# A change to a kernel

A Trainium2 kernel in raw Bass. Each change is traced through the code before it is run; then its result is given, and at the end why.

## The inputs

From the reference program:

~~~python
D_MODEL = 1024
BATCH = 1
SEQ = 256
DEPTH = 2
HEAD_DIM = 64
MOBA_HEADS = 8
DSA_HEADS = 8
MOBA_BLOCK = 256
MOBA_TOPK = 3
MOBA_QCHUNK = 32
DSA_TOPK = 256
DSA_QBLOCK = 128
IDX_HEADS = 4
IDX_DIM = 64
REL_BUCKETS = 32
REL_MAX_DIST = 1024
MLA_HEADS = 16
MLA_Q_RANK = 384
MLA_KV_RANK = 256
MLA_NOPE = 64
MLA_ROPE = 32
MLA_V = 64
MLA_QK = MLA_NOPE + MLA_ROPE
MLA_QBLOCK = 128
ROPE_BASE = 10000.0
D_FF_DENSE = 2816
N_EXPERTS = 8
TOP_K = 2
D_FF_EXPERT = 3584
EPS = 1e-6
EVEN_IN_SIZES = [MOBA_HEADS * HEAD_DIM] * 3 + [DSA_HEADS * HEAD_DIM] * 3 + [IDX_HEADS * IDX_DIM, IDX_DIM, IDX_HEADS]
D_IN_EVEN = sum(EVEN_IN_SIZES)
ODD_IN_SIZES = [MLA_Q_RANK, MLA_KV_RANK, MLA_ROPE]
D_IN_ODD = sum(ODD_IN_SIZES)
kernel_name = "hybrid_moba_dsa_mla_moe"
_drawn_inputs = setup_inputs
def setup_inputs(seed: int = 0) -> dict:
    key = jax.random.key(seed)
    ks = iter(jax.random.split(key, 40))
    f32 = jnp.float32
    def w(shape, fan_in):
        return jax.random.normal(next(ks), shape, f32) * (fan_in ** -0.5)
    def gain(shape):
        return 1.0 + 0.1 * jax.random.normal(next(ks), shape, f32)
    NE = (DEPTH + 1) // 2
    NO = DEPTH // 2
    return {
        "x": jax.random.normal(next(ks), (BATCH, SEQ, D_MODEL), f32),
        "rel_bias": 0.5 * jax.random.normal(next(ks), (REL_BUCKETS, MOBA_HEADS + DSA_HEADS), f32),
        "mix_norm_e": gain((NE, D_MODEL)),
        "w_in_e": w((NE, D_MODEL, D_IN_EVEN), D_MODEL),
        "moba_q_norm": gain((NE, HEAD_DIM)),
        "moba_k_norm": gain((NE, HEAD_DIM)),
        "dsa_q_norm": gain((NE, HEAD_DIM)),
        "dsa_k_norm": gain((NE, HEAD_DIM)),
        "w_out_e": w((NE, (MOBA_HEADS + DSA_HEADS) * HEAD_DIM, D_MODEL), (MOBA_HEADS + DSA_HEADS) * HEAD_DIM),
        "ffn_norm_e": gain((NE, D_MODEL)),
        "w_gate_e": w((NE, D_MODEL, D_FF_DENSE), D_MODEL),
        "w_up_e": w((NE, D_MODEL, D_FF_DENSE), D_MODEL),
        "w_down_e": w((NE, D_FF_DENSE, D_MODEL), D_FF_DENSE),
        "mix_norm_o": gain((NO, D_MODEL)),
        "w_in_o": w((NO, D_MODEL, D_IN_ODD), D_MODEL),
        "q_a_norm": gain((NO, MLA_Q_RANK)),
        "kv_a_norm": gain((NO, MLA_KV_RANK)),
        "w_uq": w((NO, MLA_Q_RANK, MLA_HEADS * MLA_QK), MLA_Q_RANK),
        "w_ukv": w((NO, MLA_KV_RANK, MLA_HEADS * (MLA_NOPE + MLA_V)), MLA_KV_RANK),
        "mla_q_norm": gain((NO, MLA_QK)),
        "mla_k_norm": gain((NO, MLA_QK)),
        "w_out_o": w((NO, MLA_HEADS * MLA_V, D_MODEL), MLA_HEADS * MLA_V),
        "ffn_norm_o": gain((NO, D_MODEL)),
        "w_router": w((NO, D_MODEL, N_EXPERTS), D_MODEL),
        "b_router": 0.01 * jax.random.normal(next(ks), (NO, N_EXPERTS), f32),
        "w_gate_o": w((NO, N_EXPERTS, D_MODEL, D_FF_EXPERT), D_MODEL),
        "w_up_o": w((NO, N_EXPERTS, D_MODEL, D_FF_EXPERT), D_MODEL),
        "w_down_o": w((NO, N_EXPERTS, D_FF_EXPERT, D_MODEL), D_FF_EXPERT),
    }
def setup_inputs(seed=0):
    import zlib
    import numpy as np
    out = dict(_drawn_inputs(seed))
    spreads = {}
    factors = {}
    for name, (base, spread) in spreads.items():
        noise = np.random.default_rng([zlib.crc32(name.encode()), seed]).standard_normal(out[name].shape)
        drawn = base * np.exp(spread * noise) if base else spread * noise
        out[name] = __import__('jax').numpy.asarray(drawn.astype(out[name].dtype))
    for name, factor in factors.items():
        out[name] = (out[name] * factor).astype(out[name].dtype)
    return out
~~~

## The kernel

This version passes the check below. Parts that the changes do not touch are left out, as marked.

~~~python
import concourse.bass as bass
from concourse import mybir
from contextlib import ExitStack
P = 128
S = 256
TT = S // P
D = 1024
DC = D // P
HD = 64
NH = 16
IDXH = 4
BUCKETS = 32
FFD = 2816
QR, KVR, ROPE = 384, 256, 32
QKD = 96
NE = 8
FFE = 3584
# ... lines 18 to 21 left out
K_ID, K_IOTA, K_TRI, K_ONES = 0, 128, 256, 384
# ... lines 23 to 26 left out
LOG = 384
# ... lines 28 to 31 left out
NT = 512
G_MIX_E, G_FFN_E, G_MIX_O, G_FFN_O, G_QA, G_KVA, G_HEAD, G_MLA, G_ROWS = 0, 8, 16, 24, 32, 35, 37, 41, 43
IDXW = IDXH * HD + HD + IDXH
FF_TILES = -(-FFD // NT)
FE_TILES = FFE // NT
HALF = P // 2
PAIRS = NE // 2
EW = FFE
PAIR_CHUNKS = 48
PHASES = ((False, "g"), (False, "u"), (True, "g"), (True, "u"), (False, "d"), (True, "d"))
SG, SU, DOWN, SMALL_DOWNS = 16, 24, 32, 40
E_PLACES = 11
Q = P // 4
QW = EW // 4
QB = QW // P
L_TILES, S_TILES = 3, 2
# ... lines 48 to 53 stand in the diff
SPARE_PICK_AT = 16
GROUPS = 4
LG0 = 5
GH = NH // GROUPS
def hybrid_trunk(nc, x, rel_bias, mix_norm_e, w_in_e, moba_q_norm, moba_k_norm, dsa_q_norm,
# ... lines 59 to 63 left out
    def rows(w, r0, k, c0, n):
        return w[0][r0:r0 + k * P, c0:c0 + n].rearrange("(k p) n -> p k n", p=P)
    chunks = []
    def plan(aps):
        first = len(chunks)
        chunks.extend(aps)
        return first
    IN_TILES = [(6 * NT, IDXW)] + [(n * NT, NT) for n in range(6)]
    IN_TURN = [0, 1, 2, None, 3, 4, None]
    C_IN = plan([rows(w_in_e, kh * 512, 4, c, n) for c, n in IN_TILES for kh in range(2)])
    C_OUTE = plan([rows(w_out_e, kh * 512, 4, n * NT, NT) for kh in range(2) for n in range(2)])
    FF_W = [min(NT, FFD - j * NT) for j in range(FF_TILES)]
    C_FF = plan([rows((w_gate_e, w_up_e)[u], kh * 512, 4, j * NT, FF_W[j]) for j in range(FF_TILES)
# ... lines 77 to 84 left out
    C_MOE = len(chunks)
    with ExitStack() as ctx:
        sems = {}
        def sem(name):
            if name not in sems:
                sems[name] = ctx.enter_context(nc.semaphore(name))
            return sems[name]
# ... lines 92 to 99 left out
        X = sb("X", [P, TT, D])
        a_hi = sb("a_hi", [P, DC, S], f32r)
        a_hi_at = nc.sbuf_base - 4 * DC * S
# ... lines 103 to 115 left out
        iota = cst[:, K_IOTA:K_IOTA + P]
# ... lines 117 to 120 left out
        def place(at, name, shape, dt=f32):
            n = 1
            for v in shape[1:]:
                n *= v
            assert at + n <= arena_words, (name, at + n)
            return nc.alloc_sbuf_tensor_at(name, shape, dt, offset=base + 4 * at), at + n
        xn, z = place(0, "xn", [P, TT, D])
        v0, _ = place(0, "v0", [P, TT, NH * HD])
# ... lines 129 to 133 left out
        grow, _ = place(z1 - 512, "grow", [G_ROWS, P])
        lg, z2 = place(z1, "lg", [P, 4, LOG])
        pT, _ = place(z2, "pT", [P, 2, LOG])
# ... lines 137 to 145 left out
        lg_last, _ = place(z2, "lg_last", [P, LOG])
        brow, z1 = place(z1, "brow", [16, LOG])
        bias_in, z1 = place(z1, "bias_in", [BUCKETS + 1, LOG + 16])
        z0 = TT * D
        act_hi, z = place(z0, "act_hi", [P, FFD // P, S], f32r)
        act_lo, z = place(z, "act_lo", [P, FFD // P, S], f32r)
        sg, z = place(z, "sg", [P, TT, NT])
        hn, z = place(z, "hn", [P, 2, TT, NT])
        v1, _ = place(0, "v1", [P, TT, NH * 64])
        latn, z = place(z0, "latn", [P, TT, QR + KVR])
        rot, _ = place(z0, "rot", [P, 2, TT * GH * ROPE])
        latT, z = place(z, "latT", [P, 5, S])
        lg1, z1 = place(z0, "lg1", [P, 4, LOG])
# ... lines 159 to 163 left out
        kpj, _ = place(z, "kpj", [P, TT * ROPE])
# ... lines 165 to 168 left out
        EB = FFE // P - DC
        e_hi0, z = place(z0, "e_hi", [P, EB, P], f32r)
        e_lo0, z = place(z, "e_lo", [P, EB, P], f32r)
        y_hi, z = place(z, "y_hi", [P, D], f32r)
        y_lo, z = place(z, "y_lo", [P, D], f32r)
        sge, z = place(z, "sge", [P, 4, NT])
        backT, z = place(z, "backT", [P, S], f32r)
# ... lines 176 to 193 stand in the diff
        PS = ctx.enter_context(nc.psum_tensor("PS", [P, 8, NT], f32))
        bias_dram = nc.dram_tensor("bias_scratch", [16, LOG], f32)
        raw_full = [sem(f"raw_full{i}") for i in range(RAW)]
        ex_full = [sem(f"ex_full{i}") for i in range(E_PLACES)]
        hi_done, lo_done, mm_done = sem("hi_done"), sem("lo_done"), sem("mm_done")
# ... lines 199 to 207 left out
        for c in range(C_MOE):
# ... lines 209 to 213 left out
        def spanned(i):
            return [s for s in range(RAW + STG) if s * CW < (i + 1) * EW and (s + 1) * CW > i * EW]
        FREED = {n: max(freed[s] for s in spanned(i)) for n, i in ((0, 0), (1, 4), (4, 1), (5, 5), (6, 2), (7, 6), (8, 7), (9, 3))}
        def place_of(n):
            return RING[n % E_PLACES]
        def landed(n):
            return ex_full[n % E_PLACES], 16 * (n // E_PLACES + 1)
        def before(n):
            m = n - E_PLACES
# ... lines 223 to 233 stand in the diff
        def e_block(f, low=False):
            if f < EB:
                return (e_lo0 if low else e_hi0)[:, f, :]
            return (a_lo if low else a_hi)[:, f - EB, P:2 * P]
        def e_four(t_tile, b, low=False):
# ... lines 239 to 242 left out
        def turned_blocks(e, T, j):
            f0, n = 16 * T, E_BLOCKS[T]
            return e[:, f0:f0 + 4 * n, j * Q:(j + 1) * Q].rearrange("p (g b) i -> p b g i", b=n)
        def turned_bank(bank, T):
            n = E_BLOCKS[T]
            return PS[:, bank, 0:n * P].rearrange("p (b g i) -> p b g i", b=n, i=Q)
# ... lines 249 to 272 left out
        NQ = NT // 2
        LAST_QUARTERS, ROUTE_BANK = (2, 0), 4
        LAST_TURN = ((7, 0), (3, 0))
        block = ctx.enter_context(nc.Block())
        @block.sync
        def _(sp):
            for c, src in enumerate(chunks):
                if c < 2:
                    cols = slice(c * NT, (c + 1) * NT)
                    sp.dma_start(X[:, :, cols], x[0].rearrange("(t p) d -> p t d", p=P)[:, :, cols])\
                        .then_inc(sem(f"x_in{c}"), 16)
                if c == 2:
                    sp.dma_start(cst[:, P:K_ALL], consts[:, P:K_ALL]).then_inc(sem("cst_in"), 16)
                    sp.dma_start(bias_in[:, 0:LOG], buckets).then_inc(sem("buckets_in"), 16)
                    sp.dma_start(bias_in[0:BUCKETS, LOG:LOG + 16], rel_bias).then_inc(sem("buckets_in"), 16)
                if c >= RAW:
                    sp.wait_ge(mm_done, c - RAW + 1)
# ... lines 290 to 292 left out
            def expert_chunk(p, k, e):
                n = p * PAIR_CHUNKS + k
                at = k % 8
                if n >= E_PLACES:
                    sp.wait_ge(mm_done, C_MOE + before(n) + 1)
                if k >= DOWN:
                    rows_g = w_down_o[0][bass.ds(e, 1), at // 2 * QW:(at // 2 + 1) * QW, :]
# ... lines 300 to 304 left out
                if n == LAST:
                    sp.dma_start(dst[:, :, 0:LAST_AT], src[:, :, 0:LAST_AT]).then_inc(landed(n)[0], 16)
                    sp.dma_start(dst[:, :, LAST_AT:EW], src[:, :, LAST_AT:EW]).then_inc(sem("last_full"), 16)
                else:
                    sp.dma_start(dst, src).then_inc(landed(n)[0], 16)
# ... lines 310 to 314 left out
            for n in range(E_PLACES - 1):
                if n == 2:
                    sp.wait_ge(sem("at_olo"), NH)
                if n in FREED:
                    sp.wait_ge(mm_done, FREED[n])
                expert_chunk(0, n, 0)
            sp.wait_ge(sem("hn_set"), 3)
            sp.wait_ge(mm_done, C_ROUTE + 1)
            for n in range(E_PLACES - 1, SG):
                expert_chunk(0, n, 0)
            sp.wait_ge(sem("order_set"), 1)
# ... lines 326 to 328 left out
            def spare_chunk(i, k, e):
                slot = k % RAW
                sp.wait_ge(mm_done, M_SPARE + k - RAW + 1 + i * SPARE_CHUNKS)
# ... lines 332 to 334 left out
                elif k < SPARE_DOWN:
                    w = (w_gate_o, w_up_o)[k // 2 % 2]
                    src = w[0][bass.ds(e, 1), (k % 2) * 512:(k % 2) * 512 + 512, FFE - NT:FFE]
# ... lines 338 to 344 left out
                sp.dma_start(raw[:, slot, :].rearrange("p (k n) -> p k n", k=src.shape[1]), src)\
                    .then_inc(raw_full[slot], 16)
            sp.wait_ge(sem("need_set"), 1)
            most = sp.value_load(need[0:1, SPARES:SPARES + 1], min_val=-S, max_val=S)
            with sp.If(most > 0):
                sp.wait_ge(sem("moe_add"), 8 * PAIRS)
                with sp.Fori(0, SPARES) as e:
                    tokens = sp.value_load(need[0:1, bass.ds(e, 1)], min_val=-S, max_val=S)
                    with sp.If(tokens > 0):
                        expert = sp.value_load(order[0:1, bass.ds(e, 1)], min_val=0, max_val=NE - 1)
                        for k in range(SPARE_CHUNKS):
                            spare_chunk(e, k, expert)
                    with sp.Else():
                        sp.wait_ge(mm_done, M_SPARE + e * SPARE_CHUNKS)
# ... lines 359 to 368 stand in the diff
            nsplit = [0]
            def split(c):
                assert nsplit[0] == c
                nsplit[0] += 1
# ... lines 373 to 378 left out
                nc.scalar.activation(w_r[:, hi_slot(c), 0:n], raw[:, c % RAW, 0:n], ACT.Copy).then_inc(hi_done, 1)
# ... lines 380 to 382 left out
            def norm_evac(q, half):
                for c in (2 * half, 2 * half + 1):
                    act.wait_ge(sem("norm_t"), 4 * q + c + 1)
                    for d in range(2):
                        dc = 2 * c + d
                        nc.scalar.activation(a_hi[:, dc, :], PS[:, 4 + c, d * S:(d + 1) * S], ACT.Copy,
                                             scale=gain[:, 8 * q + dc:8 * q + dc + 1]).then_inc(sem("norm_hi"), 1)
            def norm_squares(q, half):
# ... lines 391 to 394 left out
                cols = slice(half * NT, (half + 1) * NT)
# ... lines 396 to 403 left out
            def pair_step(s):
# ... lines 405 to 409 left out
                if 2 <= s < NH // 2 + 2:
                    for h in (2 * s - 4, 2 * s - 3):
# ... lines 412 to 414 left out
                        nc.scalar.activation(pT[:, h % 2, :], PS[:, 6, 0:LOG], ACT.Copy).then_inc(sem("at_pt"), 1)
# ... lines 416 to 605 left out
            def group_evac(g, half):
                for h in range(GH * g + 2 * half, GH * g + 2 * half + 2):
                    act.wait_ge(sem("grp_tr"), h + 1)
                    for s, col in enumerate((G_ROWS + 4, G_MLA + 1)):
                        nc.scalar.activation(qkT[0:QKD, h, s * S:(s + 1) * S], PS[0:QKD, turn_group_bank(h), s * S:(s + 1) * S],
                                             ACT.Copy, scale=gain[0:QKD, col:col + 1]).then_inc(sem("grp_ev"), 1)
            for g in range(GROUPS):
# ... lines 613 to 624 left out
                nc.scalar.activation(v1[:, :, g * GH * 64:(g + 1) * GH * 64].rearrange("p t (h n) -> p t h n", h=GH),
                                     kv[:, :, :, 64:128], ACT.Copy).then_inc(sem("v_read"), 1)
# ... lines 627 to 638 left out
            def turned(c, n):
                act.wait_ge(sem("norm_t"), 12 + c + 1)
                nc.scalar.activation(xT[:, 2 * c:2 * c + n, :], PS[:, 4 + c, 0:n * S].rearrange("p (d t) -> p d t", d=n),
                                     ACT.Copy).then_inc(sem("xt_act"), 1)
            def quarter_squares(q, t):
                act.wait_ge(sem("resid"), 6 + q)
                cols = slice(NT + q * NQ, NT + (q + 1) * NQ)
                dst = nst[:, 3, 2 + t:3 + t] if q else st[:, 2 + t:3 + t]
                nc.scalar.activation(junk[:, t, 0:NQ], X[:, t, cols], ACT.Square, accum_out=dst).then_inc(sem("norm_ss"), 1)
            def gathered_first():
                act.wait_ge(sem("moe_gath"), 1)
                nc.scalar.activation(xe[:, 0:4, 0:L_CAP], PS[:, FIRST_GATHER[0], 0:4 * L_CAP].rearrange("p (d t) -> p d t", d=4), ACT.Copy)\
                    .then_inc(sem("x_act"), 1)
            def gathered_small():
                act.wait_ge(sem("moe_gath"), 3)
                nc.scalar.activation(xe[:, :, L_CAP:X_CAP], PS[:, GATHER_S0, :].rearrange("p (d t) -> p d t", d=DC), ACT.Copy)\
                    .then_inc(sem("x_act"), 1)
            def gathered(p):
                for i in (0, 2):
                    act.wait_ge(sem("moe_gath"), 3 * p + i + 1)
                    a, b = GATHERED[i]
                    nc.scalar.activation(xe[:, a:b, :], PS[:, GATHER[i], 0:(b - a) * X_CAP].rearrange("p (d t) -> p d t", d=b - a),
                                         ACT.Copy).then_inc(sem("x_act"), 1)
            def large_silu(p, j):
                act.wait_ge(mm_done, C_MOE + p * PAIR_CHUNKS + 8)
                nc.scalar.activation(e_l[:, j, :], two_banks(LARGE_GATE[j]), ACT.Silu).then_inc(sem("l_silu"), 1)
            def large_turned(p, j):
                act.wait_ge(sem("l_tr"), 3 * p + j + 1)
                nc.scalar.activation(e_l[:, j, :], two_banks(LARGE_UP[j]), ACT.Copy).then_inc(sem("l_ev"), 1)
            def small_silu(p, j):
                act.wait_ge(mm_done, C_MOE + p * PAIR_CHUNKS + SU)
                nc.scalar.activation(e_s[:, j, :], two_banks(SMALL_GATE[j]), ACT.Silu).then_inc(sem("s_silu"), 1)
            def small_turned(p, j):
                act.wait_ge(sem("s_tr"), 2 * p + j + 1)
# ... lines 673 to 683 stand in the diff
                for j in range(L_TILES):
                    large_silu(p, j)
                for j in range(L_TILES):
                    large_turned(p, j)
                for j in range(S_TILES):
                    small_silu(p, j)
                for j in range(S_TILES):
# ... lines 691 to 694 left out
                small_result(p)
            def spare(i):
                for k in range(SPARE_CHUNKS):
                    act.wait_ge(raw_full[k % RAW], F_SPARE[k % RAW] + 16 * (k // RAW + 1) + i * (16 * SPARE_CHUNKS // RAW))
                    act.wait_ge(mm_done, M_SPARE + k - STG + 1 + i * SPARE_CHUNKS)
                    nc.scalar.activation(w_r[:, RAW + k % STG, :], raw[:, k % RAW, :], ACT.Copy).then_inc(hi_done, 1)
                    if k == 3:
                        for h in range(2):
                            act.wait_ge(sem("spare_gath"), 2 * i + h + 1)
                            nc.scalar.activation(a_hi[:, 4 * h:4 * h + 4, 0:P],
                                                 PS[:, 4 + h, :].rearrange("p (d t) -> p d t", d=4), ACT.Copy)\
# ... lines 706 to 738 left out
            with act.If(most > 0):
                act.wait_ge(sem("moe_add"), 8 * PAIRS)
# ... lines 741 to 752 left out
        def _(dve):
# ... lines 754 to 777 left out
            def first_gain():
                dve.wait_ge(sem("gain0_tr"), 1)
                nc.vector.tensor_copy(gain[:, 0:DC], PS[:, 0, 0:DC]).then_inc(sem("gain0_copy"), 1)
            def gains():
                dve.wait_ge(sem("gain_tr"), 1)
                nc.vector.tensor_copy(gain[:, DC:G_ROWS], PS[:, 2, DC:G_ROWS]).then_inc(sem("gain_copy"), 1)
# ... lines 784 to 1092 left out
            def group_squares(g):
                dve.wait_ge(sem("grp_sq"), 2 * g + 1)
                nc.vector.tensor_reduce(st[:, 80:80 + TH], sq1[:, 0:TT * QR].rearrange("p (a n) -> p a n", n=QKD),
                                        AX.X, ALU.add).then_inc(sem("grp_sqread"), 1)
                dve.wait_ge(sem("grp_sq"), 2 * g + 2)
                nc.vector.tensor_reduce(st[:, 80 + TH:96],
                                        sq1[:, TT * QR:TT * QR + TH * 64].rearrange("p (a n) -> p a n", n=64),
                                        AX.X, ALU.add).then_inc(sem("grp_sqread"), 1)
# ... lines 1101 to 1110 left out
            def group_queries(g):
# ... lines 1112 to 1117 left out
                nc.vector.tensor_tensor(group_rows(g)[0], PS[:, qb:qb + 2, 0:GH * QKD].rearrange("p t (h n) -> p t h n", h=GH),
                                        rq.unsqueeze(3).to_broadcast([P, TT, GH, QKD]), ALU.mult).then_inc(sem("item_read"), 1)
            def group_keys(g):
# ... lines 1121 to 1124 left out
                nc.vector.tensor_tensor(k4[:, :, :, 0:64], kv[:, :, :, 0:64],
                                        rk.unsqueeze(3).to_broadcast([P, TT, GH, 64]), ALU.mult).then_inc(sem("item_read"), 1)
# ... lines 1127 to 1148 left out
            def gained(c0, n, first):
                cols = slice(c0, c0 + n)
                dve.wait_ge(sem("resid"), first)
                nc.vector.tensor_tensor(xn[:, :, cols], X[:, :, cols], ffg[:, cols].unsqueeze(1).to_broadcast([P, TT, n]),
                                        ALU.mult).then_inc(sem("hn_set"), 1)
            def last_residual(q):
                cols = slice(NT + q * NQ, NT + (q + 1) * NQ)
# ... lines 1156 to 1223 left out
            def by_size():
# ... lines 1225 to 1245 left out
                nc.vector.tensor_copy(order[:, NE:SPARES], row(4)[0:1, 0:PAIRS]).then_inc(sem("order_set"), 1)
# ... lines 1247 to 1262 left out
            def gates():
                dve.wait_ge(sem("top_exp"), 1)
                step(nc.vector.tensor_tensor(R(4), R(4), R(6), ALU.mult))
                step(nc.vector.tensor_reduce(st[:, 42:44], R(4), AX.X, ALU.add))
                step(nc.vector.reciprocal(st[:, 40:42], st[:, 42:44]))
                step(nc.vector.tensor_tensor(R(4), R(4), st[:, 40:42].unsqueeze(2).to_broadcast([P, TT, NE]), ALU.mult))
            def picks(i, n):
                for t in range(TT):
                    ins = nc.vector.tensor_scalar(pick[:, t, :], iota[:, :], pos[:, t, bass.ds(i, 1)],
                                                  nst[:, 3, 10 + t:11 + t], ALU.is_equal, ALU.mult)
                ins.then_inc(sem(n), 1)
            def gather_picks(p, large, small):
                for t in range(TT):
                    if large:
                        ins = nc.vector.tensor_scalar(xpick[:, t, 0:L_CAP], iota[:, 0:L_CAP], pos[:, t, p:p + 1],
                                                      nst[:, 3, 10 + t:11 + t], ALU.is_equal, ALU.mult)
                    if small:
                        ins = nc.vector.tensor_scalar(xpick[:, t, L_CAP:X_CAP], iota[:, 0:S_CAP], pos[:, t, p + PAIRS:p + PAIRS + 1],
                                                      nst[:, 3, 10 + t:11 + t], ALU.is_equal, ALU.mult)
                ins.then_inc(sem("moe_pick"), 1)
            def gated_picks(dst, e, c, n, done):
                slots = [P, P // n, n]
                for t in range(TT):
                    ins = nc.vector.tensor_scalar(dst[:, t, :].rearrange("p (a s) -> p a s", s=n),
                                                  iota[:, 0:n].unsqueeze(1).to_broadcast(slots), pos[:, t, bass.ds(e, 1)],
                                                  comb[:, t, bass.ds(c, 1)], ALU.is_equal, ALU.mult)
# ... lines 1289 to 1298 stand in the diff
                dve.wait_ge(sem("moe_gath"), 2)
                nc.vector.tensor_copy(xe[:, 4:8, 0:L_CAP], PS[:, FIRST_GATHER[1], 0:4 * L_CAP].rearrange("p (d t) -> p d t", d=4))\
                    .then_inc(sem("x_dve"), 1)
            def gathered(p):
                dve.wait_ge(sem("moe_gath"), 3 * p + 2)
# ... lines 1304 to 1319 stand in the diff
                nc.vector.tensor_tensor(e_l[:, j, :], two_banks(LARGE_UP[j]), e_l[:, j, :], ALU.mult).then_inc(sem("l_mul"), 1)
            def small_mul(p, j):
# ... lines 1322 to 1330 stand in the diff
                    large_mul(p, j)
                if p:
                    for g in range(4):
                        add_back(2 * p - 1, g, BACK_S[g])
                back(p)
                if follow:
                    gather_picks(p + 1, True, True)
                for j in range(S_TILES):
                    small_mul(p, j)
                if follow:
# ... lines 1341 to 1347 stand in the diff
            def spare(i):
                picks(i + NE, "spare_pick")
                gated_picks(pickg, i + NE, i, P, "spare_pickg")
                for k in range(SPARE_CHUNKS):
                    dve.wait_ge(hi_done, H_SPARE + k + 1 + i * SPARE_CHUNKS)
# ... lines 1353 to 1419 left out
        def _(pool):
            def heads(h0, n, logits):
                for h in range(h0, h0 + n):
                    if h == NH + FFG_AT:
                        pool.wait_ge(sem("grp_tr"), NH)
                        pool.dma_start(ffg[:, :], ffn_norm_o.to_broadcast([P, D])).then_inc(sem("ffg_in"), 16)
# ... lines 1426 to 1429 left out
            for m, src in enumerate((mla_q_norm, mla_k_norm)):
                pool.dma_start(grow[G_MLA + m:G_MLA + m + 1, :].rearrange("r (a n) -> r a n", a=2),
                               src[:, 0:64].unsqueeze(1).to_broadcast([1, 2, 64])).then_inc(sem("rows_in"), 16)
            for m, src in enumerate((moba_q_norm, moba_k_norm, dsa_q_norm, dsa_k_norm)):
                pool.dma_start(grow[G_HEAD + m:G_HEAD + m + 1, :].rearrange("r (a n) -> r a n", a=2),
                               src.unsqueeze(1).to_broadcast([1, 2, HD])).then_inc(sem("rows_in"), 16)
# ... lines 1436 to 1441 left out
            pool.dma_start(gate_bias[:, :], b_router.to_broadcast([P, NE])).then_inc(sem("bias8_in"), 16)
            heads(0, NH, lg)
            pool.wait_ge(sem("resid"), 4)
            pool.dma_start(gbc[:, 0, :], mla_q_norm[:, 64:QKD].to_broadcast([P, ROPE])).then_inc(sem("gbc_in"), 16)
            pool.dma_start(gbc[:, 1, :], mla_k_norm[:, 64:QKD].to_broadcast([P, ROPE])).then_inc(sem("gbc_in"), 16)
            heads(NH, NH, lg1)
        @block.tensor
        def _(pe):
# ... lines 1450 to 1459 left out
            def part(c, first, last, k0, kn, n, bank, xh=a_hi, xl=a_lo, norm=None, amid=None):
                def body(hi, lo, low_ready):
                    for t in range(TT):
                        for k in range(kn):
                            kk = k0 + k
                            if norm is not None and t == 0:
                                pe.wait_ge(sem("norm_lo"), 8 * norm + kk + 1)
# ... lines 1467 to 1572 left out
            nc.tensor.transpose(PS[:, 0, 0:DC], grow[0:DC, :], cst[0:DC, K_ID:K_ID + DC]).then_inc(sem("gain0_tr"), 1)
# ... lines 1574 to 1707 left out
            for q in range(FFD // 256):
                pe.wait_ge(sem("ff_lo"), q + 1)
                def body(hi, lo, low_ready):
                    for half in range(2):
                        cols = slice(half * NT, (half + 1) * NT)
# ... lines 1713 to 1792 left out
            def out_quarter(c, q, kh):
                pe.wait_ge(hi_done, parts_done(c))
                pe.wait_ge(lo_done, parts_done(c))
                cols = slice(q * NQ, (q + 1) * NQ)
                hi = w_r[:, hi_slot(c), 0:4 * NT].rearrange("p (k n) -> p k n", k=4)
                lo = w_r[:, c % RAW, 0:4 * NT].rearrange("p (k n) -> p k n", k=4)
                for t in range(TT):
                    out = PS[:, LAST_QUARTERS[q] + t, 0:NQ]
                    for k in range(4):
                        kk = 4 * kh + k
# ... lines 1803 to 1806 left out
            def last_turn(c):
                for d in range(2):
                    for t in range(TT):
                        dc = 2 * c + d
                        bank, at = LAST_TURN[d] if c == 3 else (4 + c, d * S)
# ... lines 1812 to 1868 left out
            def gather_first():
                pe.wait_ge(sem("moe_pick"), 1)
                for h in range(2):
                    for d in range(4):
                        dc = 4 * h + d
                        for t in range(TT):
                            ins = nc.tensor.matmul(PS[:, FIRST_GATHER[h], d * L_CAP:(d + 1) * L_CAP], xn[:, t, dc * P:(dc + 1) * P],
                                                   xpick[:, t, 0:L_CAP], start=t == 0, stop=t == 1)
                    ins.then_inc(sem("moe_gath"), 1)
            def gather_small():
                pe.wait_ge(sem("moe_pick"), 2)
                for dc in range(DC):
                    for t in range(TT):
                        ins = nc.tensor.matmul(PS[:, GATHER_S0, dc * S_CAP:(dc + 1) * S_CAP], xn[:, t, dc * P:(dc + 1) * P],
                                               xpick[:, t, L_CAP:X_CAP], start=t == 0, stop=t == 1)
                ins.then_inc(sem("moe_gath"), 1)
            def gather(p):
                pe.wait_ge(sem("moe_pick"), p + 2)
                for i, (a, b) in enumerate(GATHERED):
                    for dc in range(a, b):
                        for t in range(TT):
                            ins = nc.tensor.matmul(PS[:, GATHER[i], (dc - a) * X_CAP:(dc - a + 1) * X_CAP],
                                                   xn[:, t, dc * P:(dc + 1) * P], xpick[:, t, :], start=t == 0, stop=t == 1)
                    ins.then_inc(sem("moe_gath"), 1)
            def turn_picks(p):
                pe.wait_ge(sem("moe_pickg"), p + 1)
                for j, (bank, off) in enumerate(PICKS):
# ... lines 1896 to 1917 stand in the diff
                if k == 0 and j == 0:
                    pe.wait_ge(sem("x_act"), 2 * p + 2 if p else 1)
                    if p:
# ... lines 1921 to 1933 stand in the diff
                    pe.wait_ge(sem("l_silu"), 3 * p + j)
                elif k == SG and j == 0:
                    pe.wait_ge(sem("l_silu"), 3 * p + 3)
                elif k == SG:
# ... lines 1938 to 1944 stand in the diff
                    pe.wait_ge(sem("s_ev"), 2 * p + 2)
            def tile_products(p, k, j):
                small, kind = PHASES[k // 8]
# ... lines 1948 to 1969 stand in the diff
                n = p * PAIR_CHUNKS + k
                pe.wait_ge(*landed(n))
                tile_waits(p, k, 0)
                acts = e_s if small else e_l
# ... lines 1974 to 1985 stand in the diff
                    ins = nc.tensor.transpose(PS[:, bank + kk // 4, kk % 4 * P:(kk % 4 + 1) * P],
                                              e[:, j, :].rearrange("p (r k) -> p k r", k=QB)[:, kk, :], ident)
                return ins
            def turn_large(p, j):
                pe.wait_ge(sem("l_mul"), 3 * p + j + 1)
                turn(e_l, j, LARGE_UP[j]).then_inc(sem("l_tr"), 1)
            def turn_small(p, j):
                pe.wait_ge(sem("s_mul"), 2 * p + j + 1)
                turn(e_s, j, SMALL_UP[j]).then_inc(sem("s_tr"), 1)
            def pair(p, follow):
                n = p * PAIR_CHUNKS
# ... lines 1997 to 2017 left out
                if p:
                    pe.wait_ge(sem("moe_add"), 8 * p)
# ... lines 2020 to 2039 left out
                if not follow:
                    pe.wait_ge(sem("moe_add"), 8 * p + 4)
# ... lines 2042 to 2066 left out
            def spare(i):
# ... lines 2068 to 2095 left out
                for s in range(4):
                    t, half = s // 2, s % 2
                    cols = slice(half * NT, (half + 1) * NT)
# ... lines 2099 to 2106 left out
            pe.wait_ge(sem("moe_add"), 8 * PAIRS)
# ... lines 2108 to 2135 left out
    half = ROPE // 2
    freqs = np.float32(10000.0) ** (-np.arange(half, dtype=np.float32) / np.float32(half))
    ang = np.arange(S, dtype=np.float32)[:, None] * freqs
    for at, f in ((K_COS, np.cos), (K_SIN, np.sin)):
# ... lines 2140 to 2167 left out
~~~

## The check

Each version is built for the chip and then run in the instruction-level simulator with its race detector on. The run must end, and the outputs must be finite and agree with the reference within bounds. A version can fail by a data race, a semaphore race, a deadlock, NaN or inf, wrong values, a read of memory that it has not written, or a refusal by the build. The simulator fills memory that was never written with NaN and refuses most reads of bytes that still belong to an earlier tile.

## Change 1, to the kernel above

~~~diff
--- before.py
+++ after.py
@@ -48,6 +48,8 @@
 L_CAP, S_CAP = L_TILES * Q, S_TILES * Q
 X_CAP = L_CAP + S_CAP
 YC = D // 4
+HALF_TILE = P // 2
+L_BLOCKS, BLOCKS = 2, 3
 SPARES = NE + PAIRS
 SPARE_DOWN = 4 * FE_TILES
 SPARE_CHUNKS = SPARE_DOWN + FFE // P // 2
@@ -176,18 +178,18 @@
         pickg = cst[:, K_TRI:K_TRI + S].rearrange("p (t s) -> p t s", t=TT)
         pick = cst[:, K_MASK:K_MASK + S].rearrange("p (t s) -> p t s", t=TT)
         e_l, z = place(z0, "e_l", [P, L_TILES, QW])
-        y_l, _ = place(z0, "y_l", [P, L_TILES, YC])
+        y_l, _ = place(z0, "y_l", [P, NT + YC])
         rt, _ = place(z0, "rt", [P, 9, TT * NE * NE])
-        y_s, _ = place(z, "y_s", [P, S_TILES, YC])
-        gpick, _ = place(z + S_TILES * YC, "gpick", [P, TT, L_TILES + S_TILES, P])
+        y_s, _ = place(z, "y_s", [P, NT])
+        gpick, _ = place(z + NT, "gpick", [P, TT, BLOCKS, P])
         e_s, z = place(z, "e_s", [P, S_TILES, QW])
-        back_s, z = place(z, "back_s", [P, S_TILES, S])
+        back_s, z = place(z, "back_s", [P, S])
         places, z2 = place(z, "places", [P, 3, EW])
         xT, z1 = place(z + 2 * EW, "xT", [P, DC, S])
         ffg, _ = place(z1, "ffg", [P, D])
         junk, _ = place(z2, "junk", [P, TT, NT])
         xe = nc.alloc_sbuf_tensor_at("xe", [P, DC, X_CAP], f32, offset=a_hi_at)
-        back_l = nc.alloc_sbuf_tensor_at("back_l", [P, L_TILES, S], f32, offset=a_hi_at + 4 * DC * X_CAP)
+        back_l = nc.alloc_sbuf_tensor_at("back_l", [P, L_BLOCKS, S], f32, offset=a_hi_at + 4 * DC * X_CAP)
         xpick = cst[:, K_MASK:K_MASK + TT * X_CAP].rearrange("p (t s) -> p t s", t=TT)
         rt_last = nm[:, :, :].rearrange("p a b -> p (a b)")
         wr = cst[:, K_COS:K_COS + DC * NE].rearrange("p (k n) -> p k n", k=DC)
@@ -223,11 +225,11 @@
             return m + 1 if m % PAIR_CHUNKS >= DOWN and m % 2 == 0 else m
         LAST = PAIRS * PAIR_CHUNKS - 1
         LAST_AT = NT + D
-        LARGE_GATE, LARGE_UP, LARGE_DOWN = (2, 4, 0), (6, 2, 4), (0, 1, 6)
-        SMALL_GATE, SMALL_UP, SMALL_DOWN = (0, 6), (2, 4), (7, 5)
+        LARGE_GATE, LARGE_UP, LARGE_DOWN = (2, 4, 0), (6, 2, 4), (0, 1)
+        SMALL_GATE, SMALL_UP, SMALL_DOWN = (0, 6), (2, 4), 7
         FIRST_GATHER, GATHER, GATHER_S0 = (4, 5), (2, 3, 4), 6
         GATHERED = ((0, 3), (3, 6), (6, 8))
-        PICKS = ((2, 0), (2, S), (3, 0), (4, 0), (4, S))
+        PICKS = ((2, 0), (2, S), (4, 0))
         BACK_L, BACK_S, LAST_BACK = (0, 1, 2, 3), (2, 3, 4, 5), (0, 1, 2, 3)
         def two_banks(b):
             return PS[:, b:b + 2, :].rearrange("p a n -> p (a n)")[:, 0:QW]
@@ -359,10 +361,10 @@
                         for slot in range(RAW):
                             sp.sem_inc(raw_full[slot], 16 * SPARE_CHUNKS // RAW)
                 sp.wait_ge(sem("spare_add"), 4 * SPARES)
-            for g in range(4):
-                cols = slice(g * YC, (g + 1) * YC)
-                sp.wait_ge(sem("moe_add"), 8 * PAIRS - 3 + g)
-                sp.dma_start(out[0].rearrange("(t p) d -> p t d", p=P)[:, :, cols], X[:, :, cols]).then_inc(sem("stored"), 16)
+            for b in range(4):
+                t, cols = b // 2, slice(b % 2 * NT, (b % 2 + 1) * NT)
+                sp.wait_ge(sem("moe_add"), 8 * PAIRS - 3 + b)
+                sp.dma_start(out[0].rearrange("(t p) d -> p t d", p=P)[:, t, cols], X[:, t, cols]).then_inc(sem("stored"), 16)
             sp.wait_ge(sem("stored"), 4 * 16)
         @block.scalar
         def _(act):
@@ -673,11 +675,11 @@
                 nc.scalar.activation(e_s[:, j, :], two_banks(SMALL_UP[j]), ACT.Copy).then_inc(sem("s_ev"), 1)
             def large_result(p):
                 act.wait_ge(mm_done, C_MOE + p * PAIR_CHUNKS + SMALL_DOWNS)
-                for j in range(L_TILES):
-                    nc.scalar.activation(y_l[:, j, :], PS[:, LARGE_DOWN[j], 0:YC], ACT.Copy).then_inc(sem("l_y"), 1)
+                nc.scalar.activation(y_l[:, 0:NT], PS[:, LARGE_DOWN[0], :], ACT.Copy).then_inc(sem("l_y"), 1)
+                nc.scalar.activation(y_l[:, NT:NT + YC], PS[:, LARGE_DOWN[1], 0:YC], ACT.Copy).then_inc(sem("l_y"), 1)
             def small_result(p):
                 act.wait_ge(mm_done, C_MOE + (p + 1) * PAIR_CHUNKS)
-                nc.scalar.activation(y_s[:, 0, :], PS[:, SMALL_DOWN[0], 0:YC], ACT.Copy).then_inc(sem("s_y0"), 1)
+                nc.scalar.activation(y_s[:, :], PS[:, SMALL_DOWN, :], ACT.Copy).then_inc(sem("s_y"), 1)
             def pair(p, follow):
                 if p == 0:
                     gathered_small()
@@ -1289,10 +1291,9 @@
                 ins.then_inc(sem(done), 1)
             def return_picks(p):
                 for t in range(TT):
-                    for e, j0, n in ((p, 0, L_TILES), (p + PAIRS, L_TILES, S_TILES)):
-                        ins = nc.vector.tensor_scalar(gpick[:, t, j0:j0 + n, :].rearrange("p j (a s) -> p j a s", s=Q),
-                                                      iota[:, 0:n * Q].rearrange("p (j s) -> p j s", s=Q).unsqueeze(2)
-                                                      .to_broadcast([P, n, 4, Q]),
+                    for j, (e, s0, n) in enumerate(((p, 0, HALF_TILE), (p, HALF_TILE, Q), (p + PAIRS, 0, HALF_TILE))):
+                        ins = nc.vector.tensor_scalar(gpick[:, t, j, :].rearrange("p (a s) -> p a s", s=n),
+                                                      iota[:, s0:s0 + n].unsqueeze(1).to_broadcast([P, P // n, n]),
                                                       pos[:, t, e:e + 1], comb[:, t, e:e + 1], ALU.is_equal, ALU.mult)
                 ins.then_inc(sem("moe_pickg"), 1)
             def gathered_first():
@@ -1304,16 +1305,14 @@
                 a, b = GATHERED[1]
                 nc.vector.tensor_copy(xe[:, a:b, :], PS[:, GATHER[1], 0:(b - a) * X_CAP].rearrange("p (d t) -> p d t", d=b - a))\
                     .then_inc(sem("x_dve"), 1)
-            def add_back(n, g, bank):
-                cols = slice(g * YC, (g + 1) * YC)
-                dve.wait_ge(sem("moe_sc"), 4 * n + g + 1)
-                nc.vector.tensor_tensor(X[:, :, cols], X[:, :, cols], PS[:, bank, :].rearrange("p (t n) -> p t n", t=TT), ALU.add)\
-                    .then_inc(sem("moe_add"), 1)
+            def add_back(n, b, bank):
+                t, cols = b // 2, slice(b % 2 * NT, (b % 2 + 1) * NT)
+                dve.wait_ge(sem("moe_sc"), 4 * n + b + 1)
+                nc.vector.tensor_tensor(X[:, t, cols], X[:, t, cols], PS[:, bank, :], ALU.add).then_inc(sem("moe_add"), 1)
             def back(p):
                 dve.wait_ge(sem("moe_turn"), p + 1)
-                nc.vector.tensor_copy(back_l[:, 0:2, :], PS[:, PICKS[0][0], :].rearrange("p (j s) -> p j s", j=2)).then_inc(sem("moe_back"), 1)
-                nc.vector.tensor_copy(back_l[:, 2, :], PS[:, PICKS[2][0], 0:S]).then_inc(sem("moe_back"), 1)
-                nc.vector.tensor_copy(back_s[:, :, :], PS[:, PICKS[3][0], :].rearrange("p (j s) -> p j s", j=2)).then_inc(sem("moe_back"), 1)
+                nc.vector.tensor_copy(back_l[:, :, :], PS[:, PICKS[0][0], :].rearrange("p (j s) -> p j s", j=2)).then_inc(sem("moe_back"), 1)
+                nc.vector.tensor_copy(back_s[:, :], PS[:, PICKS[2][0], 0:S]).then_inc(sem("moe_back"), 1)
             def large_mul(p, j):
                 dve.wait_ge(sem("l_silu"), 3 * p + j + 1)
                 dve.wait_ge(mm_done, C_MOE + p * PAIR_CHUNKS + SG)
@@ -1322,9 +1321,6 @@
                 dve.wait_ge(sem("s_silu"), 2 * p + j + 1)
                 dve.wait_ge(mm_done, C_MOE + p * PAIR_CHUNKS + DOWN)
                 nc.vector.tensor_tensor(e_s[:, j, :], two_banks(SMALL_UP[j]), e_s[:, j, :], ALU.mult).then_inc(sem("s_mul"), 1)
-            def small_result(p):
-                dve.wait_ge(mm_done, C_MOE + (p + 1) * PAIR_CHUNKS)
-                nc.vector.tensor_copy(y_s[:, 1, :], PS[:, SMALL_DOWN[1], 0:YC]).then_inc(sem("s_y1"), 1)
             def pair(p, follow):
                 return_picks(p)
                 for j in range(L_TILES):
@@ -1341,7 +1337,6 @@
                     gathered(p + 1)
                 for g in range(4):
                     add_back(2 * p, g, BACK_L[g])
-                small_result(p)
                 if not follow:
                     for g in range(4):
                         add_back(2 * p + 1, g, LAST_BACK[g])
@@ -1896,22 +1891,27 @@
                     for t in range(TT):
                         ins = nc.tensor.transpose(PS[:, bank, off + t * P:off + (t + 1) * P], gpick[:, t, j, :], ident)
                 ins.then_inc(sem("moe_turn"), 1)
-            def bring_back(of, y, tiles, banks):
+            def bring_back(of, y, tail_of, tail_y, banks):
                 for t in range(TT):
-                    for j in range(tiles):
-                        for g in range(4):
-                            rows_g = slice(g * Q, (g + 1) * Q)
-                            ins = nc.tensor.matmul(PS[:, banks[g], t * YC:(t + 1) * YC], of[rows_g, j, t * P:(t + 1) * P],
-                                                   y[rows_g, j, :], start=j == 0, stop=j == tiles - 1)
-                            if t == TT - 1 and j == tiles - 1:
-                                ins.then_inc(sem("moe_sc"), 1)
+                    rows_t = slice(t * P, (t + 1) * P)
+                    for c in range(2):
+                        rows_c = slice(c * HALF_TILE, (c + 1) * HALF_TILE)
+                        ins = nc.tensor.matmul(PS[:, banks[2 * t + c], :], of[rows_c, rows_t], y[rows_c, :],
+                                               start=True, stop=tail_y is None)
+                        if tail_y is None:
+                            ins.then_inc(sem("moe_sc"), 1)
+                    for g in (0, 2, 1, 3) if tail_y is not None else ():
+                        rows_g = slice(g * Q, (g + 1) * Q)
+                        ins = nc.tensor.matmul(PS[:, banks[2 * t + g // 2], g % 2 * YC:(g % 2 + 1) * YC], tail_of[rows_g, rows_t],
+                                               tail_y[rows_g, :], start=False, stop=g % 2 == 1)
+                        if g % 2:
+                            ins.then_inc(sem("moe_sc"), 1)
             def back_large(p):
-                pe.wait_ge(sem("l_y"), L_TILES * (p + 1))
-                bring_back(back_l, y_l, L_TILES, BACK_L)
+                pe.wait_ge(sem("l_y"), L_BLOCKS * (p + 1))
+                bring_back(back_l[:, 0, :], y_l[:, 0:NT], back_l[:, 1, :], y_l[:, NT:NT + YC], BACK_L)
             def back_small(p, banks):
-                pe.wait_ge(sem("s_y0"), p + 1)
-                pe.wait_ge(sem("s_y1"), p + 1)
-                bring_back(back_s, y_s, S_TILES, banks)
+                pe.wait_ge(sem("s_y"), p + 1)
+                bring_back(back_s, y_s, None, None, banks)
             def two_rows(block, f):
                 return block.rearrange("p (q r k) -> p q k r", r=P, k=2)[:, f // 2, f % 2, :]
             def tile_waits(p, k, j):
@@ -1921,13 +1921,11 @@
                         pe.wait_ge(sem("x_dve"), p + 1)
                         pe.wait_ge(sem("moe_add"), 8 * p - 4)
                 elif k == 0 and j == 1:
-                    if p:
-                        pe.wait_ge(sem("s_y1"), p)
-                    else:
+                    if not p:
                         pe.wait_ge(sem("x_dve"), 1)
                 elif k == 8 and j == 0:
                     if p:
-                        pe.wait_ge(sem("s_y0"), p)
+                        pe.wait_ge(sem("s_y"), p)
                     else:
                         pe.wait_ge(sem("x_act"), 2)
                 elif k == 8:
@@ -1938,7 +1936,7 @@
                     pe.wait_ge(sem("l_ev"), 3 * p + 1)
                 elif k == SU:
                     pe.wait_ge(sem("l_ev"), 3 * p + 2 + j)
-                    pe.wait_ge(sem("moe_back"), 3 * p + 2 + j)
+                    pe.wait_ge(sem("moe_back"), 2 * p + 1 + j)
                 elif k == DOWN and j == 0:
                     pe.wait_ge(sem("s_silu"), 2 * p + 2)
                 elif k == SMALL_DOWNS and j == 0:
@@ -1948,22 +1946,25 @@
                 at = k % 8
                 w = place_of(p * PAIR_CHUNKS + k)
                 tile_waits(p, k, j)
-                x0 = (L_CAP if small else 0) + j * Q
                 bank = {"g": (LARGE_GATE, SMALL_GATE), "u": (LARGE_UP, SMALL_UP)}[kind][small][j]
+                if j < 2:
+                    x0, n, of = (L_CAP if small else 0), HALF_TILE, lambda g: (2 * g + j) * QW
+                else:
+                    x0, n, of = HALF_TILE, Q, lambda g: g * QW
                 for c0, c in ((0, NT), (NT, QW - NT)):
-                    for g in range(4):
-                        ins = nc.tensor.matmul(PS[g * Q:(g + 1) * Q, bank + c0 // NT, 0:c], xe[:, at, x0:x0 + Q],
-                                               w[:, g * QW + c0:g * QW + c0 + c], start=at == 0, stop=at == DC - 1)
+                    for g in range(P // n):
+                        ins = nc.tensor.matmul(PS[g * n:(g + 1) * n, bank + c0 // NT, 0:c], xe[:, at, x0:x0 + n],
+                                               w[:, of(g) + c0:of(g) + c0 + c], start=at == 0, stop=at == DC - 1)
                 return ins
             def gate_up(p, k):
                 pe.wait_ge(*landed(p * PAIR_CHUNKS + k))
                 for j in range(S_TILES if PHASES[k // 8][0] else L_TILES):
                     ins = tile_products(p, k, j)
                 ins.then_inc(mm_done, 1)
-            def down_columns(n, kk, g):
-                if kk < 3 or (kk == 3 and g < 2):
-                    return place_of(n)[:, kk * D + g * YC:kk * D + (g + 1) * YC]
-                return place_of(n + 1)[:, kk * D + g * YC - EW:kk * D + (g + 1) * YC - EW]
+            def down_columns(n, kk, c0, c):
+                if kk * D + c0 + c <= EW:
+                    return place_of(n)[:, kk * D + c0:kk * D + c0 + c]
+                return place_of(n + 1)[:, kk * D + c0 - EW:kk * D + c0 + c - EW]
             def down(p, k):
                 small, _ = PHASES[k // 8]
                 G, half = k % 8 // 2, k % 2
@@ -1974,12 +1975,17 @@
                 for kk in range(3, QB) if half else range(3):
                     if n == LAST and kk == 5:
                         pe.wait_ge(sem("last_full"), 16)
-                    for j in range(S_TILES if small else L_TILES):
-                        bank = (SMALL_DOWN if small else LARGE_DOWN)[j]
+                    first, last = G == 0 and kk == 0, G == 3 and kk == QB - 1
+                    at = kk * P + G // 2 * HALF_TILE
+                    for c in range(2):
+                        ins = nc.tensor.matmul(PS[c * HALF_TILE:(c + 1) * HALF_TILE, SMALL_DOWN if small else LARGE_DOWN[0], :],
+                                               acts[:, G % 2, at:at + HALF_TILE], down_columns(n - half, kk, c * NT, NT),
+                                               start=first, stop=last)
+                    if not small:
+                        at = kk * P + G * Q
                         for g in range(4):
-                            ins = nc.tensor.matmul(PS[g * Q:(g + 1) * Q, bank, 0:YC],
-                                                   acts[:, j, kk * P + G * Q:kk * P + (G + 1) * Q], down_columns(n - half, kk, g),
-                                                   start=G == 0 and kk == 0, stop=G == 3 and kk == QB - 1)
+                            ins = nc.tensor.matmul(PS[g * Q:(g + 1) * Q, LARGE_DOWN[1], 0:YC], acts[:, 2, at:at + Q],
+                                                   down_columns(n - half, kk, g * YC, YC), start=first, stop=last)
                 ins.then_inc(mm_done, 1)
             def turn(e, j, bank):
                 for kk in range(QB):
~~~

### Trace

1. Hunks in order.
   - Constants: `HALF_TILE` 64, `L_BLOCKS` 2, `BLOCKS` 3.
   - Buffers: `y_l` [P, 768], `y_s` [P, 512], `gpick` [P, 2, 3, 128], `back_s` [P, 256], `back_l` [P, 2, 256]. Everything placed after `back_s` moves down 256 words.
   - Banks: `LARGE_DOWN` (0, 1), `SMALL_DOWN` 7, `PICKS` three entries in banks 2 and 4.
   - Store: per (t, half) instead of per column quarter.
   - ScalarE: `large_result` makes two copies (`l_y` +2 per pair); `small_result` makes one (`s_y`).
   - VectorE: `return_picks` three blocks, `add_back` by (t, half), `back` two copies (`moe_back` +2 per pair), and `small_result` with its wait removed.
   - TensorE: `bring_back` rewritten, `tile_waits` renumbered, gate/up on 64-token tiles, `down` rewritten.

2. Sizes. `y_l` 768 words equals the old 3*256, and `y_s` 512 equals the old 2*256. `gpick` is 768 words where it was 1280. `back_l` ends at 1280 + 512 = 1792 of the 2048 words of `a_hi`. `places` starts at 2048 + 2688 + 1792 + 256 = 6784, `xT` at 13952 and `ffg` at 16000..17024, below `junk` at 17536. Whether `ffg`, loaded early, now meets an attention buffer depends on lines 159 to 168, which are left out.

3. Gate and up. For j = 0, g = 0, 1: output partitions 64g..64g+63, tokens 0..63, columns (2g)*896. For j = 1: (2g+1)*896. For j = 2: n = 32, tokens 64..95, columns g*896. The small expert uses tokens 96..159 with j = 0, 1. Column quarter G therefore sits in tile G%2 at partition half G//2. Output starts 0 and 64 are quadrant starts, and `start=at == 0` clears only the quadrants written. Legal.

4. Down. After `turn`, quarter G at kk is `acts[:, G % 2, kk*P + G//2*64 : +64]`, matching step 3, and tile 2 is at `kk*P + G*Q`. `down_columns(n, 3, 0, 512)`: 3072+512 = 3584, so it stays in the first chunk; (3, 512, 512) goes to the second at 0. At kk = 5 the offset is 5120-3584 = 1536 = `LAST_AT`, where `last_full` is awaited. For the 256-column tail, kk = 3 with g = 1 ends at 3584. The addresses agree.

5. Picks. Block 0 has slots 0..63 repeated twice, block 1 slots 64..95 repeated four times, block 2 the small expert's 0..63 twice. `to_broadcast([P, P // n, n])` matches the rearranged destination. Shapes close.

6. `bring_back` values. For t = 0: c = 0 fills bank 0 and c = 1 bank 1, each with `start=True` over 512 columns. The tail g = 0, 2, 1, 3 adds into (bank 0, cols 0), (bank 1, cols 0), (bank 0, cols 256), (bank 1, cols 256) with `start=False`, where the bits are set. `moe_sc` rises after g = 1 and g = 3, so four per call and in the order `add_back` takes b. The small call raises it four times too.

7. Do different row tiles share a bank? Yes: g = 0 reads rows 0..31 and g = 1 rows 32..63, both writing bank 0. Formerly `banks[g]` kept each row group in its own bank. The Trainium skill's PSUM page says different row tiles may not access one bank at the same time and software must keep them apart. Only the g = 2 matmul stands between them. Whether the simulator flags this is not shown, so it remains a second suspicion.

8. Semaphore counts. `moe_back`: p = 0, k = SU, j = 0 waits 1 (bank 2 copied) before banks 2, 3; j = 1 waits 2 (bank 4 copied) before banks 4, 5. For p = 3 the waits are 7 and 8, totals 6 + 1 and 6 + 2. `l_y`: 2*(p+1). `s_y`: p before bank 6/7 is overwritten at k = 8, which covers `SMALL_DOWN` 7. Bank 5 no longer holds a small result, so the dropped `s_y1` wait at k = 0, j = 1 loses nothing there. Stores wait 29..32, met by the last four `add_back` calls in that order.

9. What else did the removed VectorE block hold? It waited `dve.wait_ge(mm_done, C_MOE + (p + 1) * PAIR_CHUNKS)`, meaning every small down of pair p was complete. The next VectorE work after it, when `follow` is true, is `return_picks(p + 1)`, which has no wait of its own and writes `gpick`.

10. Where is `gpick`? `y_s` is at z, `gpick` at z + 512, `e_s` also at z with 1792 words. So `gpick` covers words 512..1279 of `e_s`: `e_s[:, 0, 512:896]` and `e_s[:, 1, 0:384]`. Small downs k = 40..47 read `acts = e_s`; G = 0 at kk = 4 reads tile 0 words 512..575, and G = 1 at kk = 0..2 reads tile 1 words 0..319. Later chunks, G = 2 and G = 3, read the same ranges at +64.

11. What orders the new write? Before `return_picks(1)` VectorE has run `add_back(0, b, ...)`, waiting `moe_sc` 1..4. Those come from `back_large(0)`, which waits `l_y` 2, whose copies wait `mm_done` for k up to 39 only. This chain covers small downs only if `back_large` is issued after all of them. TensorE completes in order, so the `moe_sc` increment covers exactly the matmuls issued before it.

12. The issue point of `back_large` lies in left-out lines of `pair`. The printed structure permits it among the small downs: it uses banks 0..3, the small downs use bank 7, and the next pair's k = 0 waits `moe_add` 8p-4, the large adds, which would stall TensorE if `back_large` came last. If it sits there, downs up to k = 47 of pair 0 read `e_s` while VectorE writes `gpick`, with no edge between them. ScalarE's own `small_result` still waits for k = 47 before writing `y_s`, but nothing makes VectorE wait for that.

13. Other reuse. `back_s` and `back_l` of pair p are written after `add_back(2p-1, 3)` has waited `moe_sc` 8p, behind the matmuls that read them. `y_l` over `e_l` waits for k = 39, the last large down. These close.

14. Weighing. Arithmetic, shapes, counts and bank releases agree, so wrong values or a hang look unlikely. The likeliest first fault is the VectorE write of `gpick` for pair 1 over `e_s` still being read by pair 0's small downs, the ordering wait having gone with `small_result`. The row-tile sharing of step 7 ranks second and would be the same class. The doubt is the unseen position of `back_large`. The forecast is a data race.

Verdict before the run: it fails with a data race (chance of passing: 36 in 100).

### Result

The version read memory that it had not written, or went out of bounds.

~~~text
RuntimeError: Attempt to read data for sbuf tensor e_s_100 (id: 74) accessed memory that's potentially conflicting with
  - gpick_99 (line 128, 
~~~

## Trying a fix

Steps 9 to 12 found it: the message's read of `e_s_100` is a pair 0 small down, and `gpick_99` is what `return_picks(1)` writes there. The message is cut after line 128. The repair restores VectorE's wait for count `C_MOE + (p + 1) * PAIR_CHUNKS`.

~~~diff
--- before.py
+++ after.py
@@ -1338,4 +1338,5 @@
                 for g in range(4):
                     add_back(2 * p, g, BACK_L[g])
+                dve.wait_ge(mm_done, C_MOE + (p + 1) * PAIR_CHUNKS)
                 if not follow:
                     for g in range(4):
~~~

The wait stands where the removed `small_result` had it, so `return_picks(p + 1)` cannot write `gpick` before the last small down has read `e_s`. The large adds precede it, so no release that TensorE needs moves behind a new wait, and no semaphore count changes. What remains is the sharing of a bank by row tiles in `bring_back`, which this run may not have reached. A pass is the likelier outcome. Chance of passing: 80 in 100.

The patched version failed with a data race.

~~~text
PsumBankConflict: PSUM bank conflict (core 0): PE WRITE(PS) and the earlier PE WRITE(PS) both use PSUM bank 0, partitions 0-31, and nothing orders them: the earlier instruction is PE instruction #2693 and engine PE is only synchronized with PE instructions through #2676. PSUM collision: two Tensor Engine matmuls from different row tiles (stationary operands at SBUF partitions 0 and 32, tiling mode 32x128) write the same PSUM bank quadrant (partitions 0-127 and 0-127) without ordering. The PE array runs different row tiles of one tiling mode concurrently; on trn2 this is NRT error 1004 (PSUM_COLLISION) at 4 or more fp32 columns per matmul and silently wrong sums at 1-2 columns. Order the two with a semaphore wait, or put them on different banks. (neuron-cc's scheduler fences such pairs, in a pass concourse does not run; Tile serializes the accesses to each PSUM bank.)
[cut]
~~~

### A second try, on top of the first

The run shows the first fault gone: no read of `e_s` is refused, and a fault it hid now shows, the one of step 7. In `bring_back` the tail g = 0 matmul takes its stationary operand from partitions 0..31 and writes bank 0; g = 1 takes it from 32..63 and writes bank 0 too, over all 128 output partitions. These are the message's partitions 0 and 32 in mode 32x128. Only g = 2, in bank 1, is issued between them, and it orders nothing: PE is synchronized through #2676, and the earlier write is #2693. The pair g = 2 and g = 3 meets alike in bank 1, and t = 1 repeats both in banks 2 and 3. One wait per t for the completion of g = 0 and g = 2 orders all these pairs and keeps the bank layout. The message's end is cut.

~~~diff
--- before.py
+++ after.py
@@ -1893,4 +1893,5 @@
                         ins = nc.tensor.transpose(PS[:, bank, off + t * P:off + (t + 1) * P], gpick[:, t, j, :], ident)
                 ins.then_inc(sem("moe_turn"), 1)
+            tails_issued = [0]
             def bring_back(of, y, tail_of, tail_y, banks):
                 for t in range(TT):
@@ -1903,4 +1904,6 @@
                             ins.then_inc(sem("moe_sc"), 1)
                     for g in (0, 2, 1, 3) if tail_y is not None else ():
+                        if g == 1:
+                            pe.wait_ge(sem("moe_tail"), tails_issued[0])
                         rows_g = slice(g * Q, (g + 1) * Q)
                         ins = nc.tensor.matmul(PS[:, banks[2 * t + g // 2], g % 2 * YC:(g % 2 + 1) * YC], tail_of[rows_g, rows_t],
@@ -1908,4 +1911,7 @@
                         if g % 2:
                             ins.then_inc(sem("moe_sc"), 1)
+                        else:
+                            tails_issued[0] += 1
+                            ins.then_inc(sem("moe_tail"), 1)
             def back_large(p):
                 pe.wait_ge(sem("l_y"), L_BLOCKS * (p + 1))
~~~

Before g = 1 TensorE waits for every even tail issued so far, 2 per t and 4 per pair, so g = 1 and g = 3 start after the row tiles that share their banks. The wait needs only matmuls already issued, so it cannot hang, and `moe_sc` keeps its counts. The 64-row products before the tails are of another tiling mode and drew no report. A later fault may still be hidden, but a pass is likely. Chance of passing: 80 in 100.

The patched version passed the check.

The check passes, so both orders hold in the simulator; the patched version was not run on a chip. The patch cures both faults and keeps the new layout. It orders slightly more than needed: g = 1 also waits for g = 2, and VectorE also waits in the last pair, where no `return_picks` follows. "is a pair 0 small down" is likely only: the message names no pair. "no release that TensorE needs moves behind a new wait" says too much: the `moe_pickg` increment of `return_picks(p + 1)` now follows the added wait. That does no harm, since the removed `small_result` waited for the same count at the same place.

## Why change 1 failed

Before the change, VectorE's `small_result(p)` stood between `add_back(2 * p, ...)` and `return_picks(p + 1)`, and its wait for every small down protected `e_s`. What was left, `moe_sc`, follows `l_y`, whose ScalarE copies wait only for `SMALL_DOWNS`. Where TensorE issues `back_large` among the small downs is in lines left out; that some of them come after it is inferred from the first fault, which the added wait removed.

The rule for the first fault comes from the check: most reads of bytes that belong to another tile are refused. A chip could be harmed too. The Trainium skill's architecture page calls unsynchronised access to one memory a real hazard, and the downs could multiply by pick values.

The second fault has its own rule. The Trainium skill's PSUM page says that different row tiles may not access one bank at the same time and that software must keep them apart; two such TensorE writes give error 1004 or silently wrong sums. Before the change `banks[g]` gave each row group a bank of its own. The new tails pair two groups per bank, which queue order does not protect.

The trace in hindsight. Steps 9 to 12 reached the first cause. Step 14 chose the wrong class for it: "The forecast is a data race" treats the unordered write as a race report. The check's own text names a refused read of bytes that still belong to another tile. Step 10 had already shown two names over the same words.

Step 10's ranges are loose. G = 0 at kk = 4 does read tile 0 words 512 to 575, but at kk = 5 and 6 it also reads words 640 to 703 and 768 to 831. G = 1 at kk = 0 to 2 reads tile 1 words 0 to 63, 128 to 191 and 256 to 319, not all of 0 to 319; the gaps belong to G = 3.

Step 7's second suspicion was right, and step 14 named its class correctly: the run after the first try reported it as a data race. It was a fault in its own right, hidden by the first. Silence about it in the first run proved nothing, since a run shows only the fault that ends it. The patched version keeps the shared banks and orders the tails with `moe_tail`.

To carry over. When a change deletes a block that holds a wait, check which later reads and writes on that engine relied on the wait. If a later write's buffer overlays one still being read under another name, weigh this checker's refused read as well as a race report. When matmuls are regrouped over banks, check that no two different row tiles of one tiling mode write the same bank and quadrant without a wait for the first to complete or an explicit drain between them; queue order is not enough.
